# A change to a kernel

A Trainium2 kernel in raw Bass for eight cores. Each change is traced through the code before it is run; then its result is given, and at the end why.

## The inputs

From the reference program:

~~~python
D_MODEL = 1024
BATCH = 8
SEQ = 2048
DEPTH = 1
CHUNK = 64
N_META = 16
Q_BLOCK = 128
D_MIX = D_MODEL
D_POOL = D_MIX // 2
POOL_WINDOWS = (2, 4, 8, 16)
N_POOL_GROUPS = len(POOL_WINDOWS)
POOL_GROUP = D_POOL // N_POOL_GROUPS
N_HEADS = 4
QK_NOPE = 128
QK_ROPE = 64
V_HEAD = 128
D_ATTN = N_HEADS * V_HEAD
Q_LORA = 256
KV_LORA = 128
ROPE_THETA = 10000.0
EPS = 1e-6
SPLIT_POINTS = (D_POOL, 2 * D_POOL, 2 * D_POOL + Q_LORA,
                2 * D_POOL + Q_LORA + KV_LORA,
                2 * D_POOL + Q_LORA + KV_LORA + QK_ROPE)
D_IN = 2 * D_POOL + Q_LORA + KV_LORA + QK_ROPE + D_ATTN
def setup_inputs(seed: int = 0) -> dict:
    key = jax.random.key(seed)
    ks = jax.random.split(key, 16)
    f32 = jnp.float32
    def nrm(k, shape, scale):
        return jax.random.normal(k, shape, f32) * scale
    return {
        "x": nrm(ks[0], (BATCH, SEQ, D_MODEL), 1.0),
        "meta_tokens": nrm(ks[1], (N_META, D_MODEL), 1.0),
        "norm_g": 1.0 + nrm(ks[2], (DEPTH, D_MODEL), 0.02),
        "w_in": nrm(ks[3], (DEPTH, D_MODEL, D_IN), D_MODEL ** -0.5),
        "q_norm_g": 1.0 + nrm(ks[4], (DEPTH, Q_LORA), 0.02),
        "w_q_b": nrm(ks[5], (DEPTH, Q_LORA, N_HEADS * (QK_NOPE + QK_ROPE)), Q_LORA ** -0.5),
        "kv_norm_g": 1.0 + nrm(ks[6], (DEPTH, KV_LORA), 0.02),
        "w_kv_b": nrm(ks[7], (DEPTH, KV_LORA, N_HEADS * (QK_NOPE + V_HEAD)), KV_LORA ** -0.5),
        "pool_w": nrm(ks[8], (DEPTH, N_POOL_GROUPS, POOL_GROUP, POOL_GROUP), POOL_GROUP ** -0.5),
        "pool_scale": 1.0 + nrm(ks[9], (DEPTH, D_POOL), 0.02),
        "w_out": nrm(ks[10], (DEPTH, D_MIX, D_MODEL), D_MIX ** -0.5),
        "final_norm_g": 1.0 + nrm(ks[11], (D_MODEL,), 0.02),
    }
~~~

## The kernel

This version passes the check below. Parts that the changes do not touch are left out, as marked.

~~~python
import numpy as np
from contextlib import ExitStack
import concourse.bass as bass
import concourse.mybir as mybir
from concourse.bass_utils import run_bass_kernel_spmd
F32 = mybir.dt.float32
BF16 = mybir.dt.bfloat16
AF = mybir.ActivationFunctionType
ALU = mybir.AluOpType
D = 1024
NMETA = 16
EPS = 1e-6
SCALE = float((128 + 64) ** -0.5)
WIN = (2, 4, 8, 16)
NP = 8
NT = 16
# ... lines 17 to 34 stand in the diff
        out += [("op", p, i, 0), ("op", p, i, 1), ("ssq", 2 * p + i), ("fin", 2 * p + i)]
# ... lines 36 to 43 stand in the diff
def schedule():
    def latent(p):
        return [e for e in latent_units(p) if e[0] not in ("sq", "xs") or e[1] <= NT]
    ev = [("sq", 0), ("xs", 0), ("xtr", 0), ("sq", 1), ("xs", 1), ("lat", 0), ("sq", 2), ("cn", 0), ("xs", 2),
          ("wa", 0), ("wa", 1), ("ctr", 0)]
# ... lines 49 to 51 left out
    for p in range(NP):
        gates = [("ga", p, 0), ("ga", p, 1), ("pg", p, 0), ("pg", p, 1)]
        rows = []
# ... lines 55 to 60 left out
        steps = attention_steps(p)
        n_units = sum(e[0] in ON_PE for e in fill)
        done, at = 0, 0
        ev += gates[:1] + [("sc", steps[0])] + late[:2] + gates[1:]
        for i, st in enumerate(steps):
# ... lines 66 to 68 left out
            while at < len(fill) and (done < want - 1e-9 or fill[at][0] not in ON_PE):
                done += fill[at][0] in ON_PE
                ev.append(fill[at])
# ... lines 72 to 78 stand in the diff
    ev += late
    ev += [("ot", NP - 1)] + project_units(NP - 1)
    return ev
# ... lines 82 to 88 stand in the diff
    x_d = din("x", (S, D))
    meta_d = din("meta", (NMETA, D))
    wlat_d = din("w_lat", (128, 8, 448))
    wag_d = din("w_ag", (128, 8, 512))
    wpi_d = din("w_pi", (128, 8, 512))
    wpg_d = din("w_pg", (128, 8, 512))
    wqT_d = din("w_qT", (128, 4, 256))
    wkT_d = din("w_kT", (128, 4, 128))
    wqr_d = din("w_qr", (128, 2, 2, 2, 128))
    wv_d = din("w_v", (128, 4, 128))
    poolw_d = din("pool_w", (128, 4, 128))
    wo_d = din("w_o", (128, 8, D))
    gin_d = din("g_in", (128, D))
    gqkv_d = din("g_qkv", (128, 384))
    psc_d = din("p_scale", (128, 4))
# ... lines 104 to 115 stand in the diff
    for e in plan:
        if e[0] == "sc":
            step_no[e[1]] = len(step_no)
    squares, n_sq = {}, 0
    for e in plan:
# ... lines 121 to 138 stand in the diff
        def sb(name, shape, dt, at=None):
            size = (int(np.prod(shape[1:])) * mybir.dt.size(dt) + 63) // 64 * 64
            off = lo[0] if at is None else at
            if at is None:
                lo[0] += size
                assert lo[0] <= nc.sbuf_top, (name, lo[0], nc.sbuf_top)
            return nc.alloc_sbuf_tensor_at(name, list(shape), dt, offset=off)
        wlat = sb("wlat", (128, 8, 448), BF16)
        wag = sb("wag", (128, 8, 512), BF16)
        wpi = sb("wpi", (128, 8, 512), BF16)
        wpg = sb("wpg", (128, 8, 512), BF16)
        wo = sb("wo", (128, 8, D), BF16)
        wabs = sb("wabs", (128, 2, 4, 128), BF16)
        wqr = sb("wqr", (128, 2, 2, 2, 128), BF16)
        wv = sb("wv", (128, 4, 128), BF16)
        wp = sb("wp", (128, 4, 128), BF16)
        ident = sb("ident", (128, 128), BF16)
# ... lines 156 to 159 left out
        rotm = sb("rotm", (128, 128), F32)
# ... lines 161 to 169 stand in the diff
        xs = [sb("xs%d" % i, (128, D), BF16) for i in range(3)]
        sq = sb("sq", (128, D), BF16)
# ... lines 172 to 184 stand in the diff
        sgp = sb("sgp", (128, 4, 256), F32)
        ta = sb("ta", (128, 4, 272), F32)
# ... lines 187 to 194 stand in the diff
        aoT = [sb("aoT%d" % i, (128, 4, 256), BF16) for i in range(2)]
# ... lines 196 to 198 left out
        wqT = sb("wqT", (128, 4, 256), BF16, at=y_at)
        wkT = sb("wkT", (128, 4, 128), BF16, at=y_at + 2048)
# ... lines 201 to 208 left out
        filled = [sem("filled%d" % b) for b in range(NB)]
        emptied = [sem("emptied%d" % b) for b in range(NB)]
# ... lines 211 to 217 stand in the diff
        def xn_of(t):
            if t == 0:
# ... lines 220 to 238 stand in the diff
                if what in seen:
                    return False
                seen.add(what)
                return True
            def after(key):
                b, n = ring[key]
                e.wait_ge(emptied[b], n)
# ... lines 246 to 252 stand in the diff
                        e.wait_ge(emptied[b], n - 1)
                if kind == "xtr":
                    t = ev[1]
                    M = rows_of(t)[0]
                    e.wait_ge(s_xs, t + 1)
                    for c in range(8):
                        ins = e.transpose(out=unit_bf(b)[:, c, 0:M], in_=xs[t % 3][0:M, 128 * c:128 * c + 128],
                                          identity=ident[0:M, 0:M])
                    ins.then_inc(filled[b], 1)
                elif kind == "lat":
                    t = ev[1]
# ... lines 264 to 276 stand in the diff
                    e.wait_ge(s_cn, t + 1)
                    for k in range(4):
                        ins = e.transpose(out=unit_bf(b)[:, k, 0:M], in_=cn[t % 2][0:M, 128 * k:128 * k + 128],
# ... lines 280 to 313 left out
                elif kind == "v":
                    p, k = ev[1:]
                    if first("wv"):
                        e.wait_ge(d_wv, 16)
                    if k == 0:
# ... lines 319 to 342 stand in the diff
                                           rhs=xm[:, c, :], start=(c == 0), stop=(c == 7))
                    ins.then_inc(filled[b], 1)
                elif kind in ("pi", "pg"):
# ... lines 346 to 352 stand in the diff
                                           lhsT=w[:, c, 128 * (2 * k + g):128 * (2 * k + g) + 128],
                                           rhs=xnT[p % 3][:, c, :], start=(c == 0), stop=(c == 7))
                    ins.then_inc(filled[b], 1)
# ... lines 356 to 364 left out
                elif kind == "ot":
                    p = ev[1]
                    e.wait_ge(s_ao, 8 * (p + 1))
                    for h in range(4):
                        for i in range(2):
                            ins = e.transpose(out=unit_bf(b)[:, 2 * h + i, :],
                                              in_=ao[p % 2][:, i, 128 * h:128 * h + 128], identity=ident[:])
                    ins.then_inc(filled[b], 1)
# ... lines 373 to 379 stand in the diff
                    for c in range(8):
                        if c == 4 and first(("attn", p)):
                            after(("ot", p))
                        src = (poT[p % 2][:, c] if c < 4 else aoT[p % 2][:, c - 4])[:, 128 * i:128 * i + 128]
                        ins = e.matmul(bank[:, 0:512], lhsT=src, rhs=wo[:, c, 512 * hf:512 * hf + 512],
# ... lines 385 to 461 stand in the diff
                    t = ev[1]
                    M = rows_of(t)[0]
# ... lines 464 to 468 left out
                elif kind == "xtr":
                    t = ev[1]
                    M = rows_of(t)[0]
                    e.wait_ge(filled[b], n)
                    e.activation(out=xn_of(t), in_=unit_bf(b)[:, :, 0:M], func=AF.Copy).then_inc(emptied[b], 1)
                elif kind == "lat":
# ... lines 475 to 512 stand in the diff
                    e.wait_ge(filled[b], n)
                    if p >= 2:
                        e.wait_ge(s_ao, 8 * (p - 1))
                    e.activation(out=sga[p % 2][:, i, :], in_=bank[:, 0:512], func=AF.Silu).then_inc(emptied[b], 1)
# ... lines 517 to 528 left out
                elif kind == "pg":
                    p, k = ev[1:]
                    e.wait_ge(filled[b], n)
                    if p:
                        b2, n2 = ring["pm", p - 1, k]
                        e.wait_ge(emptied[b2], n2)
# ... lines 535 to 577 stand in the diff
            e.tensor_scalar(out=gqkv[:, 256:384], in0=gqkv[:, 256:384], scalar1=float(128 ** 0.5), scalar2=None,
                            op0=ALU.mult).then_inc(s_gqs, 1)
            e.wait_ge(d_gin, 16)
# ... lines 581 to 587 stand in the diff
                    t = ev[1]
                    M = rows_of(t)[0]
                    if t == 0:
                        e.wait_ge(s_gin, 1)
                    if t >= 3:
                        b2, n2 = ring["xtr", t - 3]
                        e.wait_ge(filled[b2], n2)
                    e.wait_ge(s_rstd, t + 1)
                    e.scalar_tensor_tensor(out=xs[t % 3][0:M, :], in0=xt[t % 3][0:M, :],
                                           scalar=stat[0:M, 2 * t + 1:2 * t + 2], in1=gin[0:M, :],
                                           op0=ALU.mult, op1=ALU.mult).then_inc(s_xs, 1)
                elif kind == "cn":
# ... lines 600 to 606 stand in the diff
                        table = rotm[0:M, :]
# ... lines 608 to 611 left out
                    if t:
                        e.wait_ge(s_cn, t)
                    if t >= 2:
# ... lines 615 to 629 stand in the diff
                        ins = e.tensor_tensor(out=twice[:, :, h, :],
                                              in0=kab[0:M, 0, h, :].unsqueeze(1).broadcast_to([M, 2, 32]),
                                              in1=kab[0:M, 1, 1 - h, :].unsqueeze(1).broadcast_to([M, 2, 32]), op=ALU.add)
                    ins.then_inc(s_cn, 1)
# ... lines 634 to 643 left out
                elif kind == "qr":
# ... lines 645 to 650 left out
                    e.wait_ge(emptied[b], n)
                    e.tensor_tensor(out=qr[p % 3][:, hp, :], in0=tcs[:, 0, :], in1=tcs[:, 1, :],
                                    op=ALU.add).then_inc(s_qr, 1)
                elif kind == "v" and ev[2] == 2:
# ... lines 655 to 696 stand in the diff
                    e.wait_ge(emptied[b2], n2)
                    if p == 0 and k == 0:
                        e.wait_ge(d_psc, 16)
                    e.wait_ge(filled[b], n)
                    for g in range(2):
                        ins = e.scalar_tensor_tensor(out=poT[p % 2][:, 2 * k + g, :], in0=bank[:, 256 * g:256 * g + 256],
                                                     scalar=psc[:, 2 * k + g:2 * k + g + 1], in1=sgp[:, 2 * k + g, :],
                                                     op0=ALU.mult, op1=ALU.mult)
# ... lines 705 to 711 stand in the diff
                            e.wait_ge(emptied[b2], n2)
                        if p >= 2:
                            b2, n2 = ring["ot", p - 2]
                            e.wait_ge(filled[b2], n2)
                    for h in range(2):
                        hd = head_no(p, hp, h)
# ... lines 718 to 759 left out
        def pool(e):
            def weights(out, src, done, k):
                n = 8 // k
                for q in range(k):
                    e.dma_start(out=out[:, n * q:n * q + n, :], in_=src[:, n * q:n * q + n, :]).then_inc(done, 16)
            def root(src, dst, M, add, s_mean, k):
                e.tensor_scalar(out=stat[0:M, dst:dst + 1], in0=stat[0:M, src:src + 1], scalar1=add, scalar2=None,
                                op0=ALU.add).then_inc(s_mean, 1)
                e.wait_ge(s_mean, k + 1)
                return e.tensor_tensor(out=stat[0:M, dst:dst + 1], in0=stat[0:M, dst:dst + 1], in1=cst[0:M, 2:3],
                                       op=ALU.pow)
# ... lines 771 to 788 stand in the diff
                if kind == "sq":
# ... lines 790 to 795 stand in the diff
                    M = rows_of(t)[0]
                    e.wait_ge(s_sq, squares[ev])
                    e.tensor_tensor(out=stat[0:M, c0 + 2:c0 + 4], in0=stat[0:M, c0:c0 + 2], in1=cst[0:M, 0:2],
                                    op=ALU.add).then_inc(s_lms, 1)
# ... lines 800 to 805 stand in the diff
                        e.wait_ge(d_gfin, 16)
                        e.tensor_scalar(out=gfin[:], in0=gfin[:], scalar1=32.0, scalar2=None,
                                        op0=ALU.mult).then_inc(s_gfin, 1)
                    e.wait_ge(s_oss, j + 1)
                    root(SB3 + 2 * j, SB3 + 2 * j + 1, 128, D * EPS, s_oms, j).then_inc(s_ors, 1)
        def sync(e):
            def x_load(t):
                M = rows_of(t)[0]
# ... lines 814 to 868 left out
def make_inputs(inputs, S=2048):
    f = lambda a: np.ascontiguousarray(np.asarray(a, dtype=np.float32))
    L = S + NMETA
# ... lines 872 to 886 left out
    shared = {
# ... lines 888 to 899 left out
        "g_qkv": f(np.broadcast_to(np.concatenate([np.asarray(inputs["q_norm_g"][0]),
                                                   np.asarray(inputs["kv_norm_g"][0])]).reshape(1, 384), (128, 384))),
        "p_scale": f(np.asarray(inputs["pool_scale"][0]).reshape(4, 128).T),
# ... lines 903 to 909 stand in the diff
    for b in range(x.shape[0]):
# ... lines 911 to 915 left out
def kernel(**inputs):
    S = 2048
# ... lines 918 to 923 left out
~~~

## The check

Each version is built for the chip and then run in the instruction-level simulator with its race detector on. The run must end, and the outputs must be finite and agree with the reference within bounds. A version can fail by a data race, a semaphore race, a deadlock, NaN or inf, wrong values, a read of memory that it has not written, or a refusal by the build. The simulator fills memory that was never written with NaN and refuses most reads of bytes that still belong to an earlier tile.

## Change 1, to the kernel above

~~~diff
--- before.py
+++ after.py
@@ -17,18 +17,15 @@
 NB = 3
 def rows_of(t):
     return (NMETA, 0) if t == 0 else (128, NMETA + 128 * (t - 1))
-def kb_range(m):
-    return (0, 80) if m == 0 else (80 + 128 * (m - 1), 80 + 128 * m)
 def attention_steps(p):
-    return [(p, hp, m) for hp in range(2) for m in list(range(2 * p + 1)) + ["e"]]
+    return [(p, hp, d) for hp in range(2) for d in range(p + 1)]
 def latent_units(p):
     a, b = 2 * p + 1, 2 * p + 2
     return [("sq", a + 2), ("xtr", a), ("sq", b + 2), ("xtr", b), ("xs", a + 2), ("lat", a), ("cn", a), ("xs", b + 2),
             ("lat", b), ("ctr", a), ("cn", b), ("v", p, 0), ("ctr", b), ("qr", p, 0), ("v", p, 1), ("qa", p, 0),
             ("qr", p, 1), ("v", p, 2), ("qa", p, 1)]
 def pool_units(p):
-    return [("pi", p, 0), ("pi", p, 1), ("win", p, 0), ("win", p, 1), ("win", p, 2), ("win", p, 3), ("pm", p, 0),
-            ("win", p, 4), ("pm", p, 1)]
+    return [("pi", p, 0), ("pi", p, 1), ("win", p), ("mean", p, 0), ("pm", p, 0), ("mean", p, 1), ("pm", p, 1)]
 def project_units(p):
     out = []
     for i in range(2):
@@ -36,8 +33,6 @@
     return out
 ON_PE = ("xtr", "lat", "ctr", "wa", "qa", "qr", "v", "ga", "pim", "pi", "pg", "pm", "ot", "op")
 AHEAD = 2
-def in_ring(e):
-    return e[0] in ON_PE and e[0] != "lat"
 def merged(*rows):
     keyed = [((i + 0.5) / len(r), n, i, e) for n, r in enumerate(rows) for i, e in enumerate(r)]
     return [k[3] for k in sorted(keyed)]
@@ -72,7 +67,7 @@
                 at += 1
             if i:
                 ev.append(("pv", steps[i - 1]))
-                if steps[i - 1][2] == "e":
+                if steps[i - 1][2] == p:
                     ev.append(("ao",) + steps[i - 1][:2])
         ev += fill[at:]
         late = [("pv", steps[-1]), ("ao", p, 1)]
@@ -82,7 +77,8 @@
 def build_nc(S):
     assert S == 128 * NT
     L = S + NMETA
-    LK = L + 64
+    PAD = 48
+    LK = PAD + L + 64
     nc = bass.Bass("TRN2", target_bir_lowering=False)
     def din(name, shape):
         return nc.dram_tensor(name, list(shape), F32, kind="ExternalInput").ap()
@@ -104,12 +100,12 @@
     gfin_d = din("g_fin", (128, D))
     rot_d = din("rot_t", (128, NP, 768))
     rotm_d = din("rotm_t", (NMETA, 128))
-    id_d = din("ident", (128, 128))
+    id_d = din("ident", (128, 130))
     out_d = nc.dram_tensor("out", [S, D], F32, kind="ExternalOutput").ap()
     plan = schedule()
     ring = {}
     for e in plan:
-        if in_ring(e):
+        if e[0] in ON_PE:
             assert e not in ring, e
             ring[e] = (len(ring) % NB, len(ring) // NB + 1)
     step_no = {}
@@ -121,18 +117,15 @@
         if e[0] in ("sq", "lat"):
             n_sq += 1 if e[0] == "sq" else 2
             squares[e] = n_sq
-    full_no, edge_no = {}, {}
-    for st in step_no:
-        (edge_no if st[2] == "e" else full_no)[st] = len(edge_no if st[2] == "e" else full_no)
-    full_at = {f: step_no[st] for st, f in full_no.items()}
-    edge_at = {f: step_no[st] for st, f in edge_no.items()}
+    edge_no = {st: i for i, st in enumerate(st for st in step_no if st[2] == st[0])}
+    edge_at = {i: step_no[st] for st, i in edge_no.items()}
     xr_order = [e[1] for e in plan if e[0] == "fin"]
     assert xr_order == list(range(NT))
     with ExitStack() as es:
         def sem(name):
             return es.enter_context(nc.semaphore(name))
         banks = [es.enter_context(nc.psum_tensor("bank%d" % i, [128, 512], F32)) for i in range(8)]
-        sbank, obank, lbank, gbank = banks[0:2], banks[2:4], banks[4], banks[5:8]
+        sbank, obank, gbank = banks[0:3], banks[3:5], banks[5:8]
         def unit_bf(b):
             return gbank[b][:].bitcast(BF16).rearrange("p (c m) -> p c m", c=8)
         lo = [(nc.sbuf_base + 63) // 64 * 64]
@@ -161,9 +154,7 @@
         cst = sb("cst", (128, 4), F32)
         stat = sb("stat", (128, 2 * (NT + 1) + 4 * (NT + 1) + 2 * NT), F32)
         SB2, SB3 = 2 * (NT + 1), 6 * (NT + 1)
-        ckvT = sb("ckvT", (128, LK), BF16)
-        krA = sb("krA", (128, LK), BF16)
-        krB = sb("krB", (128, LK), BF16)
+        keys = sb("keys", (128, 2, LK), BF16)
         Vaug = sb("Vaug", (128, NT, 4, 130), BF16)
         Vedge = sb("Vedge", (128, AHEAD + 1, 4, 130), BF16)
         xt = [sb("xt%d" % i, (128, D), F32) for i in range(3)]
@@ -172,13 +163,14 @@
         xm = sb("xm", (128, 8, NMETA), BF16)
         xnT = [sb("xnT%d" % i, (128, 8, 256), BF16) for i in range(3)]
         cn = [sb("cn%d" % i, (128, 512), BF16) for i in range(2)]
+        lraw = [sb("lraw%d" % i, (128, 448), F32) for i in range(2)]
         kab = sb("kab", (128, 2, 2, 32), F32)
         cqT = [sb("cqT%d" % i, (128, 2, 256), BF16) for i in range(2)]
         qa = [sb("qa%d" % i, (128, 2, 2, 256), BF16) for i in range(AHEAD + 1)]
         rot = [sb("rot%d" % i, (128, 768), F32) for i in range(2)]
         tcs_at = lo[0]
         tcs = sb("tcs", (128, 2, 256), F32)
-        ident_f = sb("ident_f", (128, 128), F32, at=tcs_at)
+        ident_f = sb("ident_f", (128, 130), F32, at=tcs_at)
         qr = [sb("qr%d" % i, (128, 2, 256), BF16) for i in range(AHEAD + 1)]
         sga = [sb("sga%d" % i, (128, 2, 512), F32) for i in range(2)]
         pin = sb("pin", (128, 4, 272), F32)
@@ -187,8 +179,7 @@
         tb = sb("tb", (128, 3, 272), F32)
         pld = sb("pld", (128, 4, 256), BF16)
         poT = [sb("poT%d" % i, (128, 4, 256), BF16) for i in range(2)]
-        pTb = [sb("pTb%d" % i, (128, 512), BF16) for i in range(3)]
-        pTe = [sb("pTe%d" % i, (128, 2, 128), BF16) for i in range(2)]
+        pTb = [sb("pTb%d" % i, (128, 512), BF16) for i in range(4)]
         pTd = [sb("pTd%d" % i, (128, 2, 2, 128), BF16) for i in range(2)]
         rden = sb("rden", (128, 8), F32)
         ao = [sb("ao%d" % i, (128, 2, 512), BF16) for i in range(2)]
@@ -211,7 +202,7 @@
         s_cst, s_kz, s_ones, s_pz = sem("s_cst"), sem("s_kz"), sem("s_ones"), sem("s_pz")
         s_ident, s_gqs, s_gin, s_gfin, s_kab = sem("s_ident"), sem("s_gqs"), sem("s_gin"), sem("s_gfin"), sem("s_kab")
         s_sq, s_ms, s_rstd, s_xs = sem("s_sq"), sem("s_ms"), sem("s_rstd"), sem("s_xs")
-        s_lat, s_lms, s_lrs, s_lfree, s_cn = sem("s_lat"), sem("s_lms"), sem("s_lrs"), sem("s_lfree"), sem("s_cn")
+        s_lms, s_lrs, s_cn = sem("s_lms"), sem("s_lrs"), sem("s_cn")
         s_qr, s_win, s_pld, s_halo = sem("s_qr"), sem("s_win"), sem("s_pld"), sem("s_halo")
         s_sc, s_ex, s_pv, s_rd, s_ao = sem("s_sc"), sem("s_ex"), sem("s_pv"), sem("s_rd"), sem("s_ao")
         s_oss, s_oms, s_ors, s_fin = sem("s_oss"), sem("s_oms"), sem("s_ors"), sem("s_fin")
@@ -220,19 +211,23 @@
                 return xm[:, :, :]
             i = (t - 1) % 2
             return xnT[(t - 1) // 2 % 3][:, :, 128 * i:128 * i + 128]
-        def key_place(buf, t):
+        def key_place(t):
             if t == 0:
-                return buf[:, 0:NMETA]
-            lo_ = NMETA + 256 * ((t - 1) // 2) + 64 * ((t - 1) % 2)
-            return buf[:, lo_:lo_ + 256].rearrange("q (s k) -> q s k", s=2)[:, :, 0:64]
-        def edge_keys(buf, p):
-            return buf[:, 144 + 256 * p:272 + 256 * p]
+                return keys[:, :, PAD:64]
+            lo_ = 64 + 256 * ((t - 1) // 2) + 64 * ((t - 1) % 2)
+            return keys[:, :, lo_:lo_ + 256].rearrange("q b (s k) -> q b s k", s=2)[:, :, :, 0:64]
+        def key_block(m):
+            return slice(128 * m, 128 * m + 128)
+        def edge(p):
+            return slice(192 + 256 * p, 320 + 256 * p)
         def head_no(p, hp, h):
             return 4 * p + 2 * hp + h
         def o_ap(p, hp, h, i, lo_, hi_):
             return obank[h][:, 130 * i + lo_:130 * i + hi_]
-        def p_full(st):
-            return pTb[full_no[st] % 3]
+        def s_bank(st, h):
+            return sbank[(2 * step_no[st] + h) % 3]
+        def p_of(st, h):
+            return pTb[(2 * step_no[st] + h) % 4]
         def pe(e):
             seen = set()
             def first(what):
@@ -246,7 +241,7 @@
             e.wait_ge(s_ident, 1)
             for ev in plan:
                 kind = ev[0]
-                if in_ring(ev):
+                if kind in ON_PE:
                     b, n = ring[ev]
                     bank = gbank[b]
                     if n > 1:
@@ -264,13 +259,11 @@
                     M = rows_of(t)[0]
                     after(("xtr", t))
                     if first("wlat"):
-                        e.wait_ge(d_wlat, 64)
-                    if t:
-                        e.wait_ge(s_lfree, t)
+                        e.wait_ge(d_wlat, 32)
                     for c in range(8):
-                        ins = e.matmul(lbank[0:M, 0:448], lhsT=xn_of(t)[:, c, :], rhs=wlat[:, c, :],
+                        ins = e.matmul(bank[0:M, 0:448], lhsT=xn_of(t)[:, c, :], rhs=wlat[:, c, :],
                                        start=(c == 0), stop=(c == 7))
-                    ins.then_inc(s_lat, 1)
+                    ins.then_inc(filled[b], 1)
                 elif kind == "ctr":
                     t = ev[1]
                     M = rows_of(t)[0]
@@ -319,24 +312,20 @@
                         after(("ctr", 2 * p + 1))
                     elif k == 1:
                         after(("ctr", 2 * p + 2))
-                    if k < 2:
-                        k0, k1 = kb_range(2 * p + k)
-                        keys, M = ckvT[:, k0:k1], k1 - k0
-                    else:
-                        keys, M = edge_keys(ckvT, p), 128
-                    e.matmul(bank[0:M, 0:512], lhsT=keys, rhs=wv[:].rearrange("q h d -> q (h d)"),
+                    which = key_block(2 * p + k) if k < 2 else edge(p)
+                    e.matmul(bank[:, 0:512], lhsT=keys[:, 0, which], rhs=wv[:].rearrange("q h d -> q (h d)"),
                              start=True, stop=True).then_inc(filled[b], 1)
                 elif kind == "ga":
                     p, i = ev[1:]
                     if first("wag"):
-                        e.wait_ge(d_wag, 64)
+                        e.wait_ge(d_wag, 32)
                     for c in range(8):
                         ins = e.matmul(bank[:, 0:512], lhsT=xn_of(2 * p + 1 + i)[:, c, :], rhs=wag[:, c, :],
                                        start=(c == 0), stop=(c == 7))
                     ins.then_inc(filled[b], 1)
                 elif kind == "pim":
                     if first("wpi"):
-                        e.wait_ge(d_wpi, 64)
+                        e.wait_ge(d_wpi, 32)
                     for g in range(4):
                         for c in range(8):
                             ins = e.matmul(bank[:, 16 * g:16 * g + 16], lhsT=wpi[:, c, 128 * g:128 * g + 128],
@@ -346,7 +335,7 @@
                     p, k = ev[1:]
                     w, d = (wpi, d_wpi) if kind == "pi" else (wpg, d_wpg)
                     if first("w" + kind):
-                        e.wait_ge(d, 64)
+                        e.wait_ge(d, 32)
                     for g in range(2):
                         for c in range(8):
                             ins = e.matmul(bank[:, 256 * g:256 * g + 256],
@@ -373,7 +362,7 @@
                 elif kind == "op":
                     p, i, hf = ev[1:]
                     if first("wo"):
-                        e.wait_ge(d_wo, 128)
+                        e.wait_ge(d_wo, 64)
                     if first(("pool", p)):
                         after(("pm", p, 0))
                         after(("pm", p, 1))
@@ -385,77 +374,65 @@
                                        start=(c == 0), stop=(c == 7))
                     ins.then_inc(filled[b], 1)
                 elif kind == "sc":
-                    p, hp, m = st = ev[1]
+                    p, hp, d = st = ev[1]
                     i = step_no[st]
-                    s = sbank[i % 2]
                     if first(("q", p, hp)):
                         after(("qa", p, hp))
                         e.wait_ge(s_qr, 2 * p + hp + 1)
-                        if p == 0:
-                            e.wait_ge(s_kz, 2)
-                    if i >= 2:
-                        e.wait_ge(s_ex, i - 1)
-                    if m != "e":
-                        k0, k1 = kb_range(m)
-                        M = k1 - k0
-                        e.matmul(s[0:M, 0:512], lhsT=ckvT[:, k0:k1],
-                                 rhs=qa[p % 3][:, hp].rearrange("q h t -> q (h t)"), start=True, stop=False)
-                        e.matmul(s[0:M, 0:256], lhsT=krA[:, k0:k1], rhs=qr[p % 3][:, hp, :], start=False, stop=False)
-                        ins = e.matmul(s[0:M, 256:512], lhsT=krB[:, k0:k1], rhs=qr[p % 3][:, hp, :],
-                                       start=False, stop=True)
+                    if first("pads"):
+                        e.wait_ge(s_kz, 1)
+                    qn = [qa[p % 3][:, hp, h, :] for h in range(2)]
+                    qh = [qr[p % 3][64 * h:64 * h + 64, hp, :] for h in range(2)]
+                    parts = [(slice(0, 256), key_block(2 * d), lambda q: q)]
+                    if d < p:
+                        parts.append((slice(256, 512), key_block(2 * d + 1), lambda q: q))
                     else:
-                        k0, k1 = kb_range(2 * p + 1)
-                        e.matmul(s[:, 0:256], lhsT=ckvT[:, k0:k1], rhs=qa[p % 3][:, hp, :, 128:256],
-                                 start=True, stop=False)
-                        e.matmul(s[:, 0:128], lhsT=krA[:, k0:k1], rhs=qr[p % 3][:, hp, 128:256],
-                                 start=False, stop=False)
-                        e.matmul(s[:, 128:256], lhsT=krB[:, k0:k1], rhs=qr[p % 3][:, hp, 128:256],
-                                 start=False, stop=True)
-                        late_q = qa[p % 3][:, hp].rearrange("q h (s t) -> q h s t", s=2)[:, :, :, 64:128]
-                        late_r = qr[p % 3][:, hp].rearrange("q (s t) -> q s t", s=2)[:, :, 64:128]
-                        e.matmul(s[:, 256:512], lhsT=edge_keys(ckvT, p), rhs=late_q, start=True, stop=False)
-                        e.matmul(s[:, 256:384], lhsT=edge_keys(krA, p), rhs=late_r, start=False, stop=False)
-                        ins = e.matmul(s[:, 384:512], lhsT=edge_keys(krB, p), rhs=late_r, start=False, stop=True)
+                        parts.append((slice(256, 384), key_block(2 * p + 1), lambda q: q[:, 128:256]))
+                        parts.append((slice(384, 512), edge(p),
+                                      lambda q: q.rearrange("q (s t) -> q s t", s=2)[:, :, 64:128]))
+                    for h in range(2):
+                        if 2 * i + h >= 3:
+                            e.wait_ge(s_ex, 2 * i + h - 2)
+                        for k, (cols, which, of) in enumerate(parts):
+                            e.matmul(s_bank(st, h)[:, cols], lhsT=keys[:, 0, which], rhs=of(qn[h]), start=(k == 0),
+                                     stop=False, skip_group_check=True)
+                    for k, (cols, which, of) in enumerate(parts):
+                        for h in range(2):
+                            ins = e.matmul(s_bank(st, h)[:, cols], lhsT=keys[64 * h:64 * h + 64, 1, which], rhs=of(qh[h]),
+                                           start=False, stop=True, skip_group_check=True)
                     ins.then_inc(s_sc, 1)
                 elif kind == "pv":
-                    p, hp, m = st = ev[1]
-                    if m == 0:
-                        for h in range(2):
-                            hd = head_no(p, hp, h)
-                            if hd >= 2:
-                                e.wait_ge(s_ao, 2 * (hd - 1))
-                    if m == 0 and first("ones"):
-                        e.wait_ge(s_ones, 2)
-                    if m == 2 * p and hp == 0:
-                        after(("v", p, 0))
-                    if m == "e" and hp == 0:
-                        after(("v", p, 1))
-                        after(("v", p, 2))
-                    e.wait_ge(s_ex, 1 + step_no[st])
-                    if m != "e":
-                        k0, k1 = kb_range(m)
-                        M = k1 - k0
-                        for h in range(2):
+                    p, hp, d = st = ev[1]
+                    if first("ones"):
+                        e.wait_ge(s_ones, 3)
+                    if d == p and hp == 0:
+                        for k in range(3):
+                            after(("v", p, k))
+                    for h in range(2):
+                        hd = head_no(p, hp, h)
+                        if d == 0 and hd >= 2:
+                            e.wait_ge(s_ao, 2 * (hd - 1))
+                        e.wait_ge(s_ex, 2 * step_no[st] + h + 1)
+                        pt = p_of(st, h)
+                        for k in range(2 if d < p else 1):
                             for i in range(2):
                                 ins = e.matmul(o_ap(p, hp, h, i, 0, 129),
-                                               lhsT=p_full(st)[0:M, 256 * h + 128 * i:256 * h + 128 * i + 128],
-                                               rhs=Vaug[0:M, m, 2 * hp + h, 0:129], start=(m == 0 and i == 0),
-                                               stop=False, skip_group_check=True)
-                    else:
-                        x = edge_no[st] % 2
-                        for h in range(2):
-                            e.matmul(o_ap(p, hp, h, 1, 0, 129), lhsT=pTe[x][:, h, :],
+                                               lhsT=pt[:, 256 * k + 128 * i:256 * k + 128 * i + 128],
+                                               rhs=Vaug[:, 2 * d + k, 2 * hp + h, 0:129],
+                                               start=(d == 0 and k == 0 and i == 0), stop=False, skip_group_check=True)
+                        if d == p:
+                            e.matmul(o_ap(p, hp, h, 1, 0, 129), lhsT=pt[:, 256:384],
                                      rhs=Vaug[:, 2 * p + 1, 2 * hp + h, 0:129], start=False, stop=False,
                                      skip_group_check=True)
                             for i in range(2):
-                                ins = e.matmul(o_ap(p, hp, h, i, 0, 129), lhsT=pTd[x][:, h, i, :],
+                                ins = e.matmul(o_ap(p, hp, h, i, 0, 129), lhsT=pTd[edge_no[st] % 2][:, h, i, :],
                                                rhs=Vedge[:, p % 3, 2 * hp + h, 0:129], start=False, stop=True,
                                                skip_group_check=True)
-                    ins.then_inc(s_pv, 1)
+                        ins.then_inc(s_pv, 1)
         def act(e):
             for ev in plan:
                 kind = ev[0]
-                if in_ring(ev):
+                if kind in ON_PE:
                     b, n = ring[ev]
                     bank = gbank[b]
                 if kind == "sq":
@@ -475,38 +452,35 @@
                     t = ev[1]
                     M = rows_of(t)[0]
                     c0 = SB2 + 4 * t
-                    e.wait_ge(s_lat, t + 1)
+                    e.wait_ge(filled[b], n)
+                    if t >= 2:
+                        e.wait_ge(s_cn, t - 1)
+                    e.activation(out=lraw[t % 2][0:M, :], in_=bank[0:M, 0:448], func=AF.Copy).then_inc(emptied[b], 1)
+                    e.wait_ge(emptied[b], n)
                     e.wait_ge(s_sq, squares[ev] - 2)
-                    e.activation(out=sq[0:M, 0:256], in_=lbank[0:M, 0:256], func=AF.Square,
+                    e.activation(out=sq[0:M, 0:256], in_=lraw[t % 2][0:M, 0:256], func=AF.Square,
                                  accum_out=stat[0:M, c0:c0 + 1]).then_inc(s_sq, 1)
-                    e.activation(out=sq[0:M, 256:384], in_=lbank[0:M, 256:384], func=AF.Square,
+                    e.activation(out=sq[0:M, 256:384], in_=lraw[t % 2][0:M, 256:384], func=AF.Square,
                                  accum_out=stat[0:M, c0 + 1:c0 + 2]).then_inc(s_sq, 1)
                 elif kind == "ctr":
                     t = ev[1]
                     M = rows_of(t)[0]
                     e.wait_ge(filled[b], n)
-                    if t == 0:
-                        e.wait_ge(s_kz, 2)
-                    else:
+                    if t:
                         i = (t - 1) % 2
                         e.activation(out=cqT[(t - 1) // 2 % 2][:, :, 128 * i:128 * i + 128], in_=unit_bf(b)[:, 0:2, :],
                                      func=AF.Copy)
-                    def part(k, rows):
-                        cols = unit_bf(b)[rows, k, 0:M]
-                        return cols if t == 0 else cols.rearrange("q (s k) -> q s k", s=2)
-                    top, low = slice(0, 64), slice(64, 128)
-                    e.activation(out=key_place(ckvT, t), in_=part(2, slice(0, 128)), func=AF.Copy)
-                    e.activation(out=key_place(krA, t)[top], in_=part(3, top), func=AF.Copy)
-                    e.activation(out=key_place(krB, t)[low], in_=part(3, low), func=AF.Copy).then_inc(emptied[b], 1)
+                    new = unit_bf(b)[:, 2:4, 0:M]
+                    if t:
+                        new = new.rearrange("q b (s k) -> q b s k", s=2)
+                    e.activation(out=key_place(t), in_=new, func=AF.Copy).then_inc(emptied[b], 1)
                 elif kind == "v" and ev[2] < 2:
                     p, k = ev[1:]
-                    k0, k1 = kb_range(2 * p + k)
-                    M = k1 - k0
                     e.wait_ge(filled[b], n)
                     if p == 0 and k == 0:
-                        e.wait_ge(s_ones, 2)
-                    e.activation(out=Vaug[0:M, 2 * p + k, :, 0:128],
-                                 in_=bank[0:M, 0:512].rearrange("q (h d) -> q h d", h=4),
+                        e.wait_ge(s_ones, 3)
+                    e.activation(out=Vaug[:, 2 * p + k, :, 0:128],
+                                 in_=bank[:, 0:512].rearrange("q (h d) -> q h d", h=4),
                                  func=AF.Copy).then_inc(emptied[b], 1)
                 elif kind == "ga":
                     p, i = ev[1:]
@@ -535,43 +509,34 @@
                     e.activation(out=sgp[:, 2 * k:2 * k + 2, :], in_=bank[:, 0:512].rearrange("q (g t) -> q g t", g=2),
                                  func=AF.Silu).then_inc(emptied[b], 1)
                 elif kind == "sc":
-                    p, hp, m = st = ev[1]
+                    p, hp, d = st = ev[1]
                     i = step_no[st]
-                    s = sbank[i % 2]
                     e.wait_ge(s_sc, i + 1)
-                    if m != "e":
-                        k0, k1 = kb_range(m)
-                        M = k1 - k0
-                        f = full_no[st]
-                        if f >= 3:
-                            e.wait_ge(s_pv, full_at[f - 3] + 1)
-                        e.activation(out=p_full(st)[0:M, :], in_=s[0:M, 0:512], func=AF.Exp,
-                                     scale=SCALE).then_inc(s_ex, 1)
-                    else:
-                        d = edge_no[st]
-                        if d >= 2:
-                            e.wait_ge(s_pv, edge_at[d - 2] + 1)
+                    for h in range(2):
+                        if i >= 2:
+                            e.wait_ge(s_pv, 2 * (i - 2) + h + 1)
+                        s, pt = s_bank(st, h), p_of(st, h)
+                        if d < p:
+                            e.activation(out=pt[:, :], in_=s[:, 0:512], func=AF.Exp, scale=SCALE).then_inc(s_ex, 1)
+                            continue
+                        x = edge_no[st]
+                        if x < 2:
+                            e.wait_ge(s_pz, 2)
                         else:
-                            e.wait_ge(s_pz, 2)
-                        e.activation(out=pTe[d % 2][:], in_=s[:, 0:256].rearrange("q (h t) -> q h t", h=2),
-                                     func=AF.Exp, scale=SCALE)
-                        diag = s[:, 256:512].rearrange("q (h s t) -> q h s t", h=2, s=2)
+                            e.wait_ge(s_pv, 2 * edge_at[x - 2] + h + 1)
+                        e.activation(out=pt[:, 0:384], in_=s[:, 0:384], func=AF.Exp, scale=SCALE)
                         for i2 in range(2):
                             r = slice(64 * i2, 64 * i2 + 64)
-                            ins = e.activation(out=pTd[d % 2][r, :, i2, 64:128], in_=diag[r, :, i2, :], func=AF.Exp,
-                                               scale=SCALE)
+                            ins = e.activation(out=pTd[x % 2][r, h, i2, 64:128],
+                                               in_=s[r, 384 + 64 * i2:448 + 64 * i2], func=AF.Exp, scale=SCALE)
                         ins.then_inc(s_ex, 1)
         def dve(e):
-            wins = [0]
-            def linked(ins):
-                ins.then_inc(s_win, 1)
-                wins[0] += 1
-            e.memset(krA[64:128, 0:L], 0.0).then_inc(s_kz, 1)
-            e.memset(krB[0:64, 0:L], 0.0).then_inc(s_kz, 1)
-            e.memset(Vaug[:, :, :, 128:130], 1.0).then_inc(s_ones, 1)
+            e.memset(Vaug[:, 1:NT, :, 128:130], 1.0).then_inc(s_ones, 1)
             e.memset(Vedge[:, :, :, 128:130], 1.0).then_inc(s_ones, 1)
             e.wait_ge(d_ident, 16)
-            e.tensor_copy(out=ident[:], in_=ident_f[:]).then_inc(s_ident, 1)
+            e.tensor_copy(out=ident[:], in_=ident_f[:, 0:128]).then_inc(s_ident, 1)
+            e.tensor_copy(out=Vaug[:, 0, :, 128:130],
+                          in_=ident_f[:, 128:130].unsqueeze(1).broadcast_to([128, 4, 2])).then_inc(s_ones, 1)
             e.wait_ge(d_gqkv, 16)
             e.tensor_scalar(out=gqkv[:, 0:256], in0=gqkv[:, 0:256], scalar1=16.0, scalar2=None,
                             op0=ALU.mult).then_inc(s_gqs, 1)
@@ -581,7 +546,7 @@
             e.tensor_scalar(out=gin[:], in0=gin[:], scalar1=32.0, scalar2=None, op0=ALU.mult).then_inc(s_gin, 1)
             for ev in plan:
                 kind = ev[0]
-                if in_ring(ev):
+                if kind in ON_PE:
                     b, n = ring[ev]
                     bank = gbank[b]
                 if kind == "xs":
@@ -600,7 +565,9 @@
                     t = ev[1]
                     M = rows_of(t)[0]
                     c0 = SB2 + 4 * t
-                    e.wait_ge(s_sq, squares["lat", t])
+                    b2, n2 = ring["lat", t]
+                    e.wait_ge(emptied[b2], n2)
+                    raw = lraw[t % 2][0:M]
                     if t == 0:
                         e.wait_ge(d_rotm, 16)
                         e.wait_ge(s_gqs, 2)
@@ -615,15 +582,15 @@
                         b2, n2 = ring["ctr", t - 2]
                         e.wait_ge(filled[b2], n2)
                     e.tensor_tensor(out=kab[0:M].rearrange("q a h r -> q a (h r)"),
-                                    in0=lbank[0:M, 384:448].unsqueeze(1).broadcast_to([M, 2, 64]),
+                                    in0=raw[:, 384:448].unsqueeze(1).broadcast_to([M, 2, 64]),
                                     in1=table.rearrange("q (a r) -> q a r", a=2), op=ALU.mult).then_inc(s_kab, 1)
                     e.wait_ge(s_lrs, t + 1)
-                    e.scalar_tensor_tensor(out=cn[t % 2][0:M, 0:256], in0=lbank[0:M, 0:256],
+                    e.scalar_tensor_tensor(out=cn[t % 2][0:M, 0:256], in0=raw[:, 0:256],
                                            scalar=stat[0:M, c0 + 2:c0 + 3], in1=gqkv[0:M, 0:256],
                                            op0=ALU.mult, op1=ALU.mult)
-                    e.scalar_tensor_tensor(out=cn[t % 2][0:M, 256:384], in0=lbank[0:M, 256:384],
+                    e.scalar_tensor_tensor(out=cn[t % 2][0:M, 256:384], in0=raw[:, 256:384],
                                            scalar=stat[0:M, c0 + 3:c0 + 4], in1=gqkv[0:M, 256:384],
-                                           op0=ALU.mult, op1=ALU.mult).then_inc(s_lfree, 1)
+                                           op0=ALU.mult, op1=ALU.mult)
                     twice = cn[t % 2][0:M, 384:512].rearrange("q (c h r) -> q c h r", c=2, h=2)
                     e.wait_ge(s_kab, t + 1)
                     for h in range(2):
@@ -655,42 +622,19 @@
                     p = ev[1]
                     e.wait_ge(filled[b], n)
                     if p == 0:
-                        e.wait_ge(s_ones, 2)
+                        e.wait_ge(s_ones, 3)
                     e.tensor_copy(out=Vedge[:, p % 3, :, 0:128],
                                   in_=bank[:, 0:512].rearrange("q (h d) -> q h d", h=4)).then_inc(emptied[b], 1)
-                elif kind == "win":
+                elif kind == "mean":
                     p, k = ev[1:]
-                    if k == 0:
-                        for kk in range(2):
-                            b2, n2 = ring["pi", p, kk]
-                            e.wait_ge(emptied[b2], n2)
-                        if p:
-                            e.wait_ge(s_pld, 4 * p)
-                        linked(e.tensor_tensor(out=ta[:, :, 1:272], in0=pin[:, :, 1:272], in1=pin[:, :, 0:271],
-                                               op=ALU.add))
-                    elif k == 1:
-                        e.wait_ge(s_win, wins[0])
-                        linked(e.tensor_tensor(out=tb[:, :, 3:272], in0=ta[:, 1:4, 3:272], in1=ta[:, 1:4, 1:270],
-                                               op=ALU.add))
-                    elif k == 2:
-                        e.wait_ge(s_win, wins[0])
-                        linked(e.tensor_tensor(out=ta[:, 2:4, 7:272], in0=tb[:, 1:3, 7:272], in1=tb[:, 1:3, 3:268],
-                                               op=ALU.add))
-                        e.wait_ge(s_win, wins[0])
-                        linked(e.tensor_tensor(out=tb[:, 2, 15:272], in0=ta[:, 3, 15:272], in1=ta[:, 3, 7:264],
-                                               op=ALU.add))
-                    else:
-                        e.wait_ge(s_win, wins[0])
-                        if p:
-                            b2, n2 = ring["pm", p - 1, 1]
-                            e.wait_ge(filled[b2], n2)
-                        for g in ((0, 1) if k == 3 else (2, 3)):
-                            e.scalar_tensor_tensor(out=pld[:, g, :], in0=(tb[:, g - 1, 16:272] if g % 2 else ta[:, g, 16:272]),
-                                                   scalar=1.0 / WIN[g], in1=pin[:, g, 16:272], op0=ALU.mult,
-                                                   op1=ALU.subtract).then_inc(s_pld, 1)
-                        if k == 4:
-                            e.wait_ge(s_pld, 4 * p + 4)
-                            e.tensor_copy(out=pin[:, :, 0:16], in_=pin[:, :, 256:272]).then_inc(s_halo, 1)
+                    e.wait_ge(s_win, 4 * p + (2, 4)[k])
+                    if p:
+                        b2, n2 = ring["pm", p - 1, 1]
+                        e.wait_ge(filled[b2], n2)
+                    for g in (2 * k, 2 * k + 1):
+                        e.scalar_tensor_tensor(out=pld[:, g, :], in0=(tb[:, g - 1, 16:272] if g % 2 else ta[:, g, 16:272]),
+                                               scalar=1.0 / WIN[g], in1=pin[:, g, 16:272], op0=ALU.mult,
+                                               op1=ALU.subtract).then_inc(s_pld, 1)
                 elif kind == "pm":
                     p, k = ev[1:]
                     b2, n2 = ring["pg", p, k]
@@ -705,7 +649,7 @@
                     ins.then_inc(emptied[b], 1)
                 elif kind == "ao":
                     p, hp = ev[1:]
-                    e.wait_ge(s_pv, edge_at[edge_no[p, hp, "e"]] + 1)
+                    e.wait_ge(s_pv, 2 * step_no[p, hp, p] + 2)
                     if hp == 0:
                         for i in range(2):
                             b2, n2 = ring["ga", p, i]
@@ -771,18 +715,8 @@
             e.memset(cst[:, 0:1], 256 * EPS).then_inc(s_cst, 1)
             e.memset(cst[:, 1:2], 128 * EPS).then_inc(s_cst, 1)
             e.memset(cst[:, 2:4], -0.5).then_inc(s_cst, 1)
-            weights(wlat, wlat_d, d_wlat, 4)
-            e.dma_start(out=wqT[:], in_=wqT_d).then_inc(d_wqT, 16)
-            e.dma_start(out=wkT[:], in_=wkT_d).then_inc(d_wkT, 16)
-            e.dma_start(out=wqr[:], in_=wqr_d).then_inc(d_wqr, 16)
-            e.dma_start(out=wv[:], in_=wv_d).then_inc(d_wv, 16)
-            weights(wag, wag_d, d_wag, 4)
-            for x in range(2):
-                e.memset(pTd[x][:], 0.0).then_inc(s_pz, 1)
-            weights(wpg, wpg_d, d_wpg, 4)
-            weights(wpi, wpi_d, d_wpi, 4)
-            e.dma_start(out=wp[:], in_=poolw_d).then_inc(d_wp, 16)
-            weights(wo, wo_d, d_wo, 8)
+            weights(wlat, wlat_d, d_wlat, 2)
+            e.memset(keys[:, :, 0:PAD], 0.0).then_inc(s_kz, 1)
             e.wait_ge(s_cst, 3)
             for ev in plan:
                 kind = ev[0]
@@ -790,6 +724,25 @@
                     t = ev[1]
                     e.wait_ge(s_sq, squares[ev])
                     root(2 * t, 2 * t + 1, rows_of(t)[0], D * EPS, s_ms, t).then_inc(s_rstd, 1)
+                    if t == 0:
+                        e.dma_start(out=wqT[:], in_=wqT_d).then_inc(d_wqT, 16)
+                        e.dma_start(out=wkT[:], in_=wkT_d).then_inc(d_wkT, 16)
+                    elif t == 1:
+                        e.dma_start(out=wqr[:], in_=wqr_d).then_inc(d_wqr, 16)
+                        e.dma_start(out=wv[:], in_=wv_d).then_inc(d_wv, 16)
+                    elif t == 2:
+                        for x in range(2):
+                            e.memset(pTd[x][:], 0.0).then_inc(s_pz, 1)
+                        weights(wag, wag_d, d_wag, 2)
+                    elif t == 3:
+                        weights(wpg, wpg_d, d_wpg, 2)
+                    elif t == 4:
+                        weights(wpi, wpi_d, d_wpi, 2)
+                        e.dma_start(out=wp[:], in_=poolw_d).then_inc(d_wp, 16)
+                    elif t in (5, 6):
+                        c = 4 * (t - 5)
+                        for x in (c, c + 2):
+                            e.dma_start(out=wo[:, x:x + 2, :], in_=wo_d[:, x:x + 2, :]).then_inc(d_wo, 16)
                 elif kind == "lat":
                     t = ev[1]
                     c0 = SB2 + 4 * t
@@ -800,6 +753,26 @@
                     e.wait_ge(s_lms, t + 1)
                     e.tensor_tensor(out=stat[0:M, c0 + 2:c0 + 4], in0=stat[0:M, c0 + 2:c0 + 4], in1=cst[0:M, 2:4],
                                     op=ALU.pow).then_inc(s_lrs, 1)
+                elif kind == "win":
+                    p = ev[1]
+                    for k in range(2):
+                        b2, n2 = ring["pi", p, k]
+                        e.wait_ge(emptied[b2], n2)
+                    if p:
+                        e.wait_ge(s_pld, 4 * p)
+                    e.tensor_tensor(out=ta[:, :, 1:272], in0=pin[:, :, 1:272], in1=pin[:, :, 0:271],
+                                    op=ALU.add).then_inc(s_win, 1)
+                    e.wait_ge(s_win, 4 * p + 1)
+                    e.tensor_tensor(out=tb[:, :, 3:272], in0=ta[:, 1:4, 3:272], in1=ta[:, 1:4, 1:270],
+                                    op=ALU.add).then_inc(s_win, 1)
+                    e.wait_ge(s_win, 4 * p + 2)
+                    e.tensor_tensor(out=ta[:, 2:4, 7:272], in0=tb[:, 1:3, 7:272], in1=tb[:, 1:3, 3:268],
+                                    op=ALU.add).then_inc(s_win, 1)
+                    e.wait_ge(s_win, 4 * p + 3)
+                    e.tensor_tensor(out=tb[:, 2, 15:272], in0=ta[:, 3, 15:272], in1=ta[:, 3, 7:264],
+                                    op=ALU.add).then_inc(s_win, 1)
+                    e.wait_ge(s_pld, 4 * p + 4)
+                    e.tensor_copy(out=pin[:, :, 0:16], in_=pin[:, :, 256:272]).then_inc(s_halo, 1)
                 elif kind == "ssq":
                     j = ev[1]
                     if j == 0:
@@ -903,7 +876,7 @@
         "g_fin": f(np.broadcast_to(np.asarray(inputs["final_norm_g"]).reshape(1, D), (128, D))),
         "rot_t": f(np.concatenate([cos_f, sin_f, by_row], axis=2)),
         "rotm_t": f(tok[:NMETA]),
-        "ident": np.eye(128, dtype=np.float32),
+        "ident": f(np.concatenate([np.eye(128), np.tile(np.arange(128)[:, None] >= 48, (1, 2))], axis=1)),
     }
     x = np.asarray(inputs["x"], dtype=np.float32)
     maps = []
~~~

### Trace

1. Hunks in order.
   - `attention_steps` goes to p+1 steps per head pair, each covering two key blocks. `kb_range` and `in_ring` go, so "lat" joins the three-bank ring.
   - `pool_units` becomes seven entries: `("win", p), ("mean", p, 0), ("pm", p, 0), ("mean", p, 1), ("pm", p, 1)` after two "pi".
   - PAD=48 columns are added. `ckvT`, `krA` and `krB` become `keys` (128, 2, LK).
   - `sbank` has three banks, `obank` two, `gbank` three. `lraw` is new, `pTb` is four deep, `pTe` is gone.
   - `ident` input is 130 wide; its last two columns feed the ones of `Vaug[:, 0]`.
   - Weight loads use fewer DMAs, and most start inside Pool's "sq" branch.
   - s_ex and s_pv count per head.
   - Window sums and the halo copy move from VectorE to Pool under "win"; the pooling difference stays on VectorE under "mean".

2. PSUM and space. Banks 0:3, 3:5 and 5:8 make eight. `keys` takes 2·2176·2 = 8704 bytes in place of 3·2128·2 = 12768. `lraw` adds 3584, `pTb` adds 1024, `pTe` gave 1024. The sum falls.

3. Key layout. t=0 fills 48:64. t=1 fills 64:128 and 192:256; t=2 fills 128:192 and 256:320. `key_block(1)` is 128:256, the old 80:208 moved by 48, and `edge(0)` is 192:320, the old 144:272 moved by 48. For t=16, `lo_` is 1920 and its view ends at 2176 = LK. All in bounds.

4. Does the PE read pad columns before they are zero? `("v", 0, 0)` reads `keys[:, 0, 0:128]` and waits for ctr 1, not for s_kz; `first("pads")` stands in "sc". The memset of the pads is issued on Pool before `root` for t=1, a 128-partition Pool instruction whose s_rstd leads through xs, lat, cn and ctr to that matmul. Each Q7 core takes its own share of the instructions in turn, so all eight shares of t=1's root end after their shares of the memset. That chain closes it. Pad scores are 0 and their exp is 1, but V is 0 there and the ones column is 0 for rows below 48, so the sums are unaffected.

5. Score slots. Head index j = 2i+h uses bank j%3 and waits s_ex ≥ j-2, which is exactly the exp of j-3. For i=0 no wait; i=1, h=1 (j=3) waits 1. `pTb` slot j%4 was last used by j-4, and `s_pv, 2 * (i - 2) + h + 1` is j-3 completed heads, covering it. `pTd` waits its edge two back, same head. s_sc follows the last rope matmul, and the PE finishes matmuls in program order, so both banks are complete.

6. Do the rope matmuls put two row tiles in one bank? Within one step head 0 uses partitions 0:64 and its own bank, head 1 uses 64:128 and another; a later step gives a bank to the other head only behind the s_ex wait of step 5. The first `start` in each bank clears the bits of the whole bank, as the Trainium skill's PSUM page says of `first_mm`; later parts find their columns clear and overwrite, then the rope terms add. Correct sums.

7. "lat". ACT copies to `lraw[t%2]` after s_cn ≥ t-1, so cn t-2 has read it. The squares wait on `emptied[b], n`, and cn on VectorE waits the same count. The lbank semaphores s_lat and s_lfree have no printed reader left. Closed.

8. Weights. Two DMAs give 32 and the waits are 32; `wo` receives 0:2, 2:4, 4:6 and 6:8, total 64. Whether "pim" stands after sq 4 lies in lines left out.

9. Pool's "win" operands are all SBUF fp32, which Pool may read. s_win goes 4p+1 to 4p+4 with a wait between each pair. "mean" 0 needs ta[0] and tb[0], ready at 4p+2 and not overwritten by the third and fourth sums. Data order is sound.

10. Can Pool finish "win" p before its following work is needed? The branch ends with `e.wait_ge(s_pld, 4 * p + 4)` and the halo copy. s_pld reaches 4p+4 only after both means: each makes two increments. So Pool stays inside "win" until VectorE has executed `("mean", p, 1)`. Before, the halo copy ran on VectorE itself behind the last `win`, and Pool waited for none of this.

11. What does VectorE meet before that mean? The list is interleaved by `merged`, with key (i+0.5)/len. Pool entries: win 2.5/7 = 0.357, mean 0 at 0.5, mean 1 at 5.5/7 = 0.786. A full latent row has 19 entries: lat b is index 8, 8.5/19 = 0.447; cn b is index 10, 10.5/19 = 0.553. Both lie between win and mean 1.

12. Run it. Pool starts win p, issues four sums and waits s_pld ≥ 4p+4. VectorE does mean 0, so s_pld is 4p+2. VectorE next comes to cn b and waits `s_lrs, t + 1`. s_lrs for b is raised by Pool's "lat" branch, which stands after win p in Pool's stream. Pool waits on mean 1; VectorE cannot reach mean 1. A cycle with no timing in it.

13. Does the unseen composition of `rows` (lines 55 to 60) save it? If the project row is interleaved as eight entries, ssq is at 2.5/8 = 0.31 and fin at 0.44 for i=0, then 0.81 and 0.94. With a leading "ot" (nine), ssq is 0.389 and fin 0.5, which forms the same cycle through s_ors. If pool and project entries form one row of 16, win is 0.156 and mean 1 is 0.344, while lat a is 0.289 and cn a 0.342, still between. Only emitting the pool entries without interleaving would avoid it. `rows`, `merged` and the filling loop, which keeps the order of `fill`, point to interleaving.

14. The remaining waits, such as "ao" on `2 * step_no[p, hp, p] + 2`, agree with the per-head counts.

15. Weighing. Values, slots and ordering hold in the printed lines. The cycle of steps 10 to 12 holds on every schedule once a latent row is interleaved with the pool row, likely in the first fill. The one doubt is the unprinted composition. The forecast is a deadlock between Pool in "win" and VectorE in "cn".

Verdict before the run: it deadlocks (chance of passing: 17 in 100).

### Result

The version deadlocked.

~~~text
DeadlockException: Deadlock detected!
simulate(): machine quiescent with 5 timeline(s) still parked — deadlock:
  Core 0: PL waits for DVE, DVE waits for PL.
  Core 0: PL is stuck at I-5530 (EventSemaphore, just before kernel.py:775): s_pld (Sem151) is 0 and must be >= 4. DVE I-4693 (TensorScalarPtr, kernel.py:635) would add 1, but comes 7 instructions after I-4686, where DVE is stuck; 31 more instructions would add to it.
  Core 0: DVE is stuck at I-4686 (EventSemaphore, just before kernel.py:588): s_lrs (Sem147) is 6 and must be >= 7. PL I-5535 (TensorTensor, kernel.py:754) would add 1, but comes 5 instructions after I-5530, where PL is stuck; 10 more instructions would add to it.
  Core 0: SP is stuck at I-5797 (EventSemaphore, just before kernel.py:790): s_qr (Sem149) is 4 and must be >= 6. DVE I-4704 (TensorTensor, kernel.py:619) would add 1, but comes 18 instructions after I-4686, where DVE is stuck; 11 more instructions would add to it.
  Core 0: ACT is stuck at I-3817 (EventSemaphore, just before kernel.py:471): filled2 (Sem129) is 14 and must be >= 15. PE I-543 (Matmult, kernel.py:272) would add 1, but comes 4 instructions after I-539, where PE is stuck; 56 more instructions would add to it.
  Core 0: PE is stuck at I-539 (EventSemaphore, just before kernel.py:272): s_cn (Sem148) is 6 and must be >= 7. DVE I-4691 (TensorTensor, kernel.py:597) would add 1, but comes 5 instructions after I-4686, where DVE is stuck; 10 more instructions would add to it.
~~~

## Trying a fix

Step 12 has the cycle: PL in "win" 0 needs s_pld 4, DVE in "cn" 6 needs s_lrs 7. Unlike there, s_pld is 0, so neither mean ran. The halo copy must leave "win"; at `("mean", p, 1)` it stays on Pool, after the window sums.

~~~diff
--- before.py
+++ after.py
@@ -772,4 +772,6 @@
                     e.tensor_tensor(out=tb[:, 2, 15:272], in0=ta[:, 3, 15:272], in1=ta[:, 3, 7:264],
                                     op=ALU.add).then_inc(s_win, 1)
+                elif kind == "mean" and ev[2] == 1:
+                    p = ev[1]
                     e.wait_ge(s_pld, 4 * p + 4)
                     e.tensor_copy(out=pin[:, :, 0:16], in_=pin[:, :, 256:272]).then_inc(s_halo, 1)
~~~

Pool now reaches "lat" 6 before it waits for the means, and its new wait is for an event at the same place in the plan, so that cycle is gone. The counts of s_pld, s_win and s_halo are unchanged. The next window likely still follows the copy through the unprinted "pi" wait. Later attention steps and values, which the deadlock hid, remain the risk; passing is likelier than not. Chance of passing: 80 in 100.

The patched version passed the check.

The run confirms that moving the wait and the halo copy to `("mean", p, 1)` ends the cycle, and that no later fault stops the check; the patched version was not run on a chip. It cures the fault and keeps the sums and the copy on Pool. Pool still stops at that entry until VectorE has made both means. VectorE's own "mean" branch is another place for the copy. That "pi" waits on s_halo remains a guess at left-out lines.

## Why change 1 failed

All engines walk one `plan`, so no cycle forms when the event that satisfies each wait stands at an earlier entry, or at the same entry with no circle of waits inside it. The old `win` kept this rule: VectorE made the sums, the means and the copy itself, and Pool took no part. The new `win` broke it, since Pool waited there for means that stand at later entries. The rule comes from the code. A chip would hang as well: the Trainium skill's architecture page gives each engine its own instruction stream, joined only by semaphores, and neither stream can pass its wait.

The trace in hindsight. Steps 10 to 12 decided it, and the cycle they describe is the one that occurred.

Step 12 is false in "VectorE does mean 0, so s_pld is 4p+2": for p=0 that would be 2, and the message has 0. VectorE stopped before mean 0. The keys of step 11 (cn b 0.553, mean 0 0.5) put this `cn` behind mean 0, but the real order puts it ahead of mean 0.

Step 13 guessed at the composition of `rows`, which is left out; its link through s_ors has no printed reader. Its claim that only emitting the pool entries without interleaving avoids the cycle, and the claim of step 15 that any interleaving makes it, are too strong: the cycle needs a `lat` and its `cn` between `win` and `mean` 1, which another interleaving need not place there. Step 8 left the `pim` order open to unprinted lines, and the patched version passed with it unchanged. The result settles the doubt of step 15: the rows are interleaved so that a `lat` and its `cn` fall between `win` and `mean`.

To carry over. When work moves to another engine in a plan that all engines walk in order, check that each wait stands no earlier in the plan than the event that satisfies it; if it does, list what the signalling engine must first receive from the waiting one.
